# A change to a kernel

A Trainium2 kernel in Tile. Each change is traced through the code before it is run; then its result is given, and at the end why.

## The inputs

From the reference program:

~~~python
D_MODEL = 1024
BATCH = 1
SEQ = 1024
DEPTH = 1
GRID_W = 64
CTX_LEN = 256
N_MOD = 6
FNET_GROUPS = 8
FNET_GROUP_DIM = 64
FNET_WIDTH = FNET_GROUPS * FNET_GROUP_DIM
RET_HEADS = 8
RET_DK = 64
RET_DV = 64
RET_QK_WIDTH = RET_HEADS * RET_DK
RET_V_WIDTH = RET_HEADS * RET_DV
RET_CHUNK = 128
RET_DECAY_BASE = 5.0
IN_WIDTH = FNET_WIDTH + 2 * RET_QK_WIDTH + 2 * RET_V_WIDTH
IN_SPLITS = (FNET_WIDTH, FNET_WIDTH + RET_QK_WIDTH, FNET_WIDTH + 2 * RET_QK_WIDTH,
             FNET_WIDTH + 2 * RET_QK_WIDTH + RET_V_WIDTH)
MIX_WIDTH = FNET_WIDTH + RET_V_WIDTH
ROPE_BASE = 10000.0
N_EXPERTS = 32
TOP_K = 4
D_EXPERT = D_MODEL
SWIGLU_LIMIT = 7.0
SWIGLU_ALPHA = 1.702
MOE_BLOCK = 128
NORM_EPS = 1e-6
kernel_name = "hybrid_fnet_retention_moe_dit"
_first_inputs = setup_inputs
_narrow_inputs = setup_inputs
~~~

The reference program's inputs, by name, type and shape:

~~~text
x: float32 [1, 1024, 1024]
c: float32 [1, 1024]
ctx: float32 [1, 256, 1024]
c_ctx: float32 [1024]
mod_w: float32 [1, 1024, 6144]
mod_b: float32 [1, 6144]
norm_w: float32 [1, 2, 1024]
w_in: float32 [1, 1024, 2560]
w_out: float32 [1, 1024, 1024]
ret_decay: float32 [1, 2, 8]
ret_norm_w: float32 [1, 512]
router_w: float32 [1, 1024, 32]
router_b: float32 [1, 32]
expert_w1: float32 [1, 32, 1024, 2048]
expert_b1: float32 [1, 32, 2048]
expert_w2: float32 [1, 32, 1024, 1024]
expert_b2: float32 [1, 32, 1024]
final_norm_w: float32 [1024]
~~~

## The kernel

This version passes the check below. Parts that the changes do not touch are left out, as marked.

~~~python
from collections import defaultdict, deque
from contextlib import ExitStack
import numpy as np
import concourse.bass as bass
import concourse.tile as tile
from concourse import mybir
F32 = mybir.dt.float32
F32R = mybir.dt.float32r
BF = mybir.dt.bfloat16
I32 = mybir.dt.int32
U32 = mybir.dt.uint32
AF = mybir.ActivationFunctionType
OP = mybir.AluOpType
AX = mybir.AxisListType
PS = bass.MemoryType.PSUM
EPS = 1e-6
D = 1024
NT = 8
NCT = 2
NE = 32
# ... lines 21 to 27 left out
ALPHA = 1.702
NRAW = 5
def whole(r):
    return 2 if CAPS[r] <= 140 else 1
BY_LOAD = [192, 176, 168, 162, 162, 156, 152, 150, 148, 146, 142, 140, 138, 136, 134, 132,
           130, 128, 128, 126, 122, 120, 118, 114, 112, 110, 108, 108, 104, 104, 92, 84]
ORDER = list(range(32))
CAPS = [BY_LOAD[q] for q in ORDER]
CMAX = max(BY_LOAD)
C7 = float(7.0 * ALPHA / (1.0 + np.exp(-7.0 * ALPHA)))
MAXB = 64
LN2 = float(np.log(2.0))
def constants():
# ... lines 41 to 53 left out
    cc, sc = np.cos(a) / 256, np.sin(a) / 256
    c["chan"] = np.stack([np.block([[cc, z], [z, cc]]), np.block([[sc, z], [z, sc]])], axis=1)
    pos = np.arange(1024)
# ... lines 57 to 63 left out
    misc = np.zeros((128, 5, 128))
# ... lines 65 to 70 left out
    cols = np.zeros((128, 8))
# ... lines 72 to 76 left out
    cols[:, 5] = i % 32
    cols[:, 6] = 1024 + i
    cols[:, 7] = i
    caps = np.asarray(CAPS)[i % 32]
# ... lines 81 to 91 stand in the diff
        self.nc, self.tc, self.T = nc, tc, T
        self.dump, self.upto = dump, upto
    def dumpt(self, name, t):
        if self.dump is not None and name in self.dump:
# ... lines 96 to 108 left out
    def build(self):
        nc, tc, T = self.nc, self.tc, self.T
        with ExitStack() as es:
            const = es.enter_context(tc.tile_pool(name="const", bufs=1))
# ... lines 113 to 115 left out
            nc.sync.dma_start(sc[:, :, 1], T["c_ctx"].rearrange("(p k) -> p k", k=8))
            self.sc = sc
            misc = const.tile([128, 5, 128], F32, name="misc")
            nc.scalar.dma_start(misc, T["misc"])
# ... lines 120 to 127 stand in the diff
            self.m5c = const.tile([128, 8], F32, name="m5c")
# ... lines 129 to 147 stand in the diff
        nc, tc, T = self.nc, self.tc, self.T
        ident, cols, misc = self.ident, self.cols, self.misc
        with ExitStack() as es:
            p1 = es.enter_context(tc.tile_pool(name="p1", bufs=1))
            up = es.enter_context(tc.tile_pool(name="up", bufs=1))
            sm = es.enter_context(tc.tile_pool(name="sm", bufs=2))
            pm = es.enter_context(tc.tile_pool(name="pm", bufs=4, space=PS))
            pt = es.enter_context(tc.tile_pool(name="pt", bufs=2, space=PS))
            po = es.enter_context(tc.tile_pool(name="po", bufs=2, space=PS))
            with tc.manual_schedule():
                self.mixing(p1, up, sm, pm, pt, po)
    def mixing(self, p1, up, sm, pm, pt, po):
        nc, T = self.nc, self.T
        ident, cols, misc = self.ident, self.cols, self.misc
        def unit(dt=F32):
            return up.tile([128, 512], dt, name="u", bufs=NU)
# ... lines 164 to 167 left out
        def bank(pool=pm, name="mm"):
            return pool.tile([128, 512], F32, name=name)
# ... lines 170 to 173 left out
        def a4(ap):
            return ap.rearrange("p (a n) -> p a n", a=4)
        def wide(col, n):
            return col.unsqueeze(2).to_broadcast([128, col.shape[1], n])
# ... lines 178 to 184 left out
        slots, fill = defaultdict(list), deque()
        self.tick, self.credit, self.rate = 0, 0.0, 0.0
        def at(n, f):
            slots[self.tick + n].append(f)
# ... lines 189 to 208 left out
        def product(ps, lhs, rhs, late=0):
# ... lines 210 to 233 left out
        def stream(src, use, gate=99):
# ... lines 235 to 254 left out
        def weights(src, gate, scale=None, order=range(8)):
# ... lines 256 to 259 left out
                    def upper():
                        p.append(unit(F32R))
                        if s is None:
                            nc.scalar.activation(p[0], raw, AF.Copy)
                        else:
                            nc.scalar.activation(p[0], raw, AF.Copy, scale=s)
                    def lower():
                        hi, lo = p[0], half()
                        if s is None:
                            nc.vector.tensor_sub(lo, raw, hi)
                        else:
                            nc.vector.scalar_tensor_tensor(lo, raw, s, hi, op0=OP.mult, op1=OP.subtract)
                        got.append((hi, lo))
# ... lines 273 to 281 left out
        nc.scalar.dma_start(lg, bcast(T["ret_decay"], 0, 16))
        rows = p1.tile([68, 128], F32, name="rows")
        for name, r0, n in (("mod_b", 0, 48), ("norm_w", 48, 16), ("ret_norm_w", 64, 4)):
            nc.scalar.dma_start(rows[r0:r0 + n, :], bass.AP(tensor=T[name].tensor, offset=T[name].offset, ap=[[128, n], [1, 128]]))
# ... lines 286 to 291 stand in the diff
        nc.vector.tensor_copy(scr[:, :, 0:2], sc)
        nc.vector.tensor_sub(scr[:, :, 2:4], sc, scr[:, :, 0:2])
        sel = p1.tile([4, 2], F32, name="sel")
        nc.vector.tensor_add(sel, ident[0:4, 0:2], ident[0:4, 2:4])
        ps = bank(pt, "tr")
# ... lines 297 to 302 left out
        xT = [[None, None] for _ in range(8)]
        cT = [None] * 4
        src = {}
        def load(t):
            src[t] = pair()
            row = T["x"][0, t * 128:(t + 1) * 128, :] if t < NT else T["ctx"][0, (t - NT) * 128:(t - NT + 1) * 128, :]
            for hf in range(2):
                nc.sync.dma_start(src[t][hf], row[:, hf * 512:(hf + 1) * 512])
# ... lines 311 to 373 left out
                    stage["ps"] = pm.tile([4, 512], F32, name="mm")
# ... lines 375 to 391 left out
        mcol = po.tile([128, 16, 2], F32, name="po")
# ... lines 393 to 450 left out
        modc = p1.tile([128, 4, 8], F32, name="modc")
# ... lines 452 to 454 left out
                ps = pt.tile([128, 4], F32, name="tr")
# ... lines 456 to 486 left out
        def turn4(x, evac):
            ps = bank(pt, "tr")
            for a in range(4):
                nc.tensor.transpose(ps[:, a * 128:(a + 1) * 128], x[:, a * 128:(a + 1) * 128], ident)
            return evac(ps)
        rope = p1.tile([128, NT, 2, 32], F32, name="rope")
        nc.scalar.dma_start(rope, T["rope"])
        rw = p1.tile([128, 8, NE], F32, name="rw")
        nc.scalar.dma_start(rw, T["router_w"][0].rearrange("(k p) n -> p k n", p=128))
        rb = p1.tile([128, NE], F32, name="rb")
# ... lines 497 to 585 left out
        order = [NT, NT + 1] + list(range(NT))
# ... lines 587 to 702 left out
        for t in range(NT - 1, -1, -1):
# ... lines 704 to 708 left out
            gs[t] = unit()
            nc.scalar.activation(gs[t], ps, AF.Silu)
        begin(wf, 4, 0.2, 40)
# ... lines 712 to 717 stand in the diff
                if q is None or q[2] != 99:
                    break
                fill.remove(q)
                q[1]()
            nc.vector.tensor_mul(modc[:, 2, :], modc[:, 2, :], colv[:, 56:64])
            nc.vector.tensor_copy(self.m5c, modc[:, 3, :])
        def spread(c, hf):
# ... lines 725 to 731 stand in the diff
        for t in (0, 4, 1, 5, 2, 6, 3, 7):
            ps = proj(wf, t)
# ... lines 734 to 767 left out
        for ct in range(4):
            cs = slice(ct * 128, (ct + 1) * 128)
            U, V = unit(), unit()
            for par in range(2):
                ps = bank()
                product(ps, [(eo[k, par][0][:, cs], eo[k, par][1][:, cs]) for k in range(4)], dft[4 * par:4 * par + 4])
                nc.scalar.activation(U[:, par * 256:par * 256 + 256], ps[:, 0:256], AF.Copy)
                nc.vector.tensor_copy(V[:, par * 256:par * 256 + 256], ps[:, 256:512])
# ... lines 776 to 781 stand in the diff
        for ct in range(4):
            nc.vector.tensor_copy(fr[ct][1][:, 0:1], ps[:, ct:ct + 1])
# ... lines 784 to 789 left out
        def norm2(t, x):
            h2 = pair()
            rs = self.rms(sm, x, pair2())
            for hf in range(2):
# ... lines 794 to 810 stand in the diff
        def again(t):
# ... lines 812 to 817 stand in the diff
                again(t + 1)
            c0 = (t % 4) * 128
# ... lines 820 to 822 left out
            for hf in range(2):
# ... lines 824 to 828 left out
                nc.vector.tensor_add(x[hf], x[hf], tmp)
                nc.sync.dma_start(self.acc[t * 128:(t + 1) * 128, hf * 512:(hf + 1) * 512], x[hf])
# ... lines 831 to 971 stand in the diff
        nc.vector.tensor_copy(dst[..., 0], src)
        nc.vector.tensor_sub(r1, src, dst[..., 0])
        nc.vector.tensor_copy(dst[..., 1], r1)
        nc.vector.tensor_sub(dst[..., 2], r1, dst[..., 1])
# ... lines 976 to 993 stand in the diff
            for t in range(NT):
                a = self.ep.tile([128, D], F32, name="rows")
                nc.sync.dma_start(a, self.acc[t * 128:(t + 1) * 128, :])
                o = self.ep.tile([128, D], F32, name="orow", bufs=2)
                ss = self.es_.tile([128, 3], F32, name="ss")
                nc.scalar.activation(o, a, AF.Square, accum_out=ss[:, 0:1])
# ... lines 1000 to 1009 stand in the diff
                return
# ... lines 1011 to 1022 stand in the diff
        def upper(g, a):
            if g < len(G):
                parts[g, a] = self.upper(raw[g, a], G[g][1] < 4)
        def lower(g, a):
            if g < len(G):
# ... lines 1028 to 1063 stand in the diff
                rows[r, b] = self.ep.tile([128, D], F32, name="rows")
                nc.gpsimd.indirect_dma_start(out=rows[r, b][0:m, :], out_offset=None, in_=self.Hd, in_offset=bass.IndirectOffsetOnAxis(ap=idx[0:m, :], axis=0))
        def turn(r):
# ... lines 1067 to 1069 left out
            X[r] = self.ep.tile([128, 8, 2 * n], F32R, name="xT", bufs=1)
# ... lines 1071 to 1082 left out
        def finish(r):
# ... lines 1084 to 1086 left out
            def step(b, m, idx, gate, h):
                if h == 0:
                    out[b] = self.ep.tile([128, D], F32, name="orow", bufs=2)
                ps = self.px.tile([128, 4, 128], F32, name="px")
                for k in range(4):
                    nc.tensor.transpose(ps[0:m, k, :], Y[r][:, 4 * h + k, b * 128:b * 128 + m], self.ident)
                def rest():
                    nc.scalar.activation(out[b][0:m, h * 512:(h + 1) * 512], ps[0:m].rearrange("p a n -> p (a n)"), AF.Copy, scale=gate[0:m, :])
                    if h:
                        nc.gpsimd.indirect_dma_start(out=self.acc, out_offset=bass.IndirectOffsetOnAxis(ap=idx[0:m, :], axis=0), in_=out[b][0:m, :], in_offset=None, compute_op=OP.add)
# ... lines 1097 to 1122 stand in the diff
                af = self.ep.tile([128, 8, n], F32, name="af", bufs=1)
                side = finish(r - 1)
            if c == 4:
                Y[r] = self.ep.tile([128, 8, n], F32, name="yT", bufs=1)
            def second(ps, i, j, ks):
                first, last = 0 in ks, 7 in ks
# ... lines 1129 to 1135 left out
            for a in range(2):
                rest = [side.pop(0)() for _ in range(min(len(side), 2 if c >= 4 else 1))]
                if len(pss) <= a:
                    pss.append(self.ph.tile([128, 2, 512], F32, name="ph"))
# ... lines 1140 to 1146 left out
                        pss.append(self.ph.tile([128, 2, 512], F32, name="ph"))
# ... lines 1148 to 1169 left out
                late = stages[2:]
# ... lines 1171 to 1173 left out
                    for j in (0, 1):
                        second(pss[0], j, j, range(6, 8))
                    side = turn(r + 1)
# ... lines 1177 to 1182 stand in the diff
                sels[r + 4] = select(r + 4)
            if c == 5 and r + 2 < NE:
                gather(r + 2)
# ... lines 1186 to 1195 left out
        ps = self.px.tile([128, 4, 128], F32, name="px")
# ... lines 1197 to 1221 left out
    def yout(self, ps, j0, yT, n, bias, parted=4):
# ... lines 1223 to 1239 left out
    def upper(self, raw, pairs):
        hi = self.wp.tile(list(raw.shape), F32R, name="hi", bufs=5)
        self.nc.scalar.activation(self.views(hi, pairs, True), self.views(raw, pairs, False), AF.Copy)
        return hi
    def lower(self, raw, hi, pairs):
        lo = self.wp.tile(list(raw.shape), BF, name="lo", bufs=4)
        self.nc.vector.tensor_sub(self.views(lo, pairs, True), self.views(raw, pairs, False), self.views(hi, pairs, True))
        return hi, lo
# ... lines 1248 to 1255 left out
        nc, T = self.nc, self.T
        xT, blocks = fetched
        w1 = T["expert_w1"][0][bass.ds(e, 1)].rearrange("a (k p) n -> (a p) k n", p=128)
        w2 = T["expert_w2"][0][bass.ds(e, 1)].rearrange("a (k p) n -> (a p) k n", p=128)
        def load(src, c, pairs):
            out = []
            for a in range(2):
                raw = self.wp.tile([128, 4, 512], F32, name="raw", bufs=NRAW)
                nc.sync.dma_start(raw, src[:, 4 * a:4 * a + 4, c * 512:(c + 1) * 512])
                out.append(self.lower(raw, self.upper(raw, pairs), pairs))
            return out
# ... lines 1267 to 1271 left out
                ps = self.ph.tile([128, 2, 512], F32, name="ph")
# ... lines 1273 to 1280 left out
                ps = self.ph.tile([128, 2, 512], F32, name="ph")
# ... lines 1282 to 1285 left out
        for b, (m, idx, inf) in enumerate(blocks):
            o = self.ep.tile([128, D], F32, name="orow", bufs=2)
            for g in range(2):
                ps = self.px.tile([128, 4, 128], F32, name="px")
# ... lines 1290 to 1294 left out
        nc, cols = self.nc, self.cols
        xT = self.ep.tile([128, 8, 2 * n], F32R, name="xT", bufs=1)
        ip = self.px.tile([128, 8], F32, name="px")
        for t in range(NT):
            nc.tensor.matmul(ip[:, 0:6], sel[:, t, :], aux(t), start=t == 0, stop=t == NT - 1)
        inf = self.es_.tile([128, 8], F32, name="info")
        idx = self.es_.tile([128, 1], I32, name="idxo")
# ... lines 1302 to 1307 left out
        rows = self.ep.tile([128, D], F32, name="rows")
# ... lines 1309 to 1312 left out
    def overflow(self):
        nc, tc, T = self.nc, self.tc, self.T
        cnt = nc.values_load(self.nblk[0:1, 0:1], min_val=0, max_val=MAXB)
        with tc.For_i(0, cnt, 1) as b:
            par = self.es_.tile([128, 4], F32, name="par")
            nc.sync.dma_start(par, self.tab[bass.ds(b, 1), :].to_broadcast([128, 4]))
# ... lines 1319 to 1325 stand in the diff
                nc.vector.tensor_mul(tmp, src, oh[:, None, :].to_broadcast([128, NT, NE]))
                nc.vector.tensor_reduce(pc[:, i, :], tmp, axis=AX.X, op=OP.add)
            nc.vector.tensor_scalar(pc[:, 0, :], pc[:, 0, :], par[:, 1:2], None, op0=OP.subtract)
# ... lines 1329 to 1343 stand in the diff
def kernel(**inputs):
    import concourse.bacc as bacc
# ... lines 1346 to 1348 left out
    T = {n: nc.dram_tensor(f"in_{n}_dram", arrays[f"in_{n}_dram"].shape, F32, kind="ExternalInput").ap() for n in INPUTS}
    for n, a in constants().items():
        arrays[f"const_{n}"] = a
        T[n] = nc.dram_tensor(f"const_{n}", a.shape, F32, kind="ExternalInput").ap()
# ... lines 1353 to 1357 left out
~~~

## The check

Each version is built for the chip and then run in the instruction-level simulator with its race detector on. The run must end, and the outputs must be finite and agree with the reference within bounds. A version can fail by a data race, a semaphore race, a deadlock, NaN or inf, wrong values, a read of memory that it has not written, or a refusal by the build. The simulator fills memory that was never written with NaN and refuses most reads of bytes that still belong to an earlier tile. Tile gives a tile its slot at its first write; tiles of one tag take their slots in the order in which the code first writes them, while other ready work may be reordered; a deadlock over slots is found when the kernel is built.

## Change 1, to the kernel above

~~~diff
--- before.py
+++ after.py
@@ -81,11 +81,7 @@
     cols = np.concatenate([cols, caps[:, None], i[:, None] + 1024, i[:, None] + 1152], axis=1)
     c["cols"] = cols
     c["caps"] = np.tile(np.asarray(CAPS)[None], (128, 1))
-    rows = np.zeros((128, 3, 256))
-    rows[:, 0] = 1 + np.arange(256)[None]
-    rows[:, 1] = np.arange(256)[None] % 32
-    rows[:, 2] = np.tile(ORDER, 8)[None]
-    c["rows"] = rows
+    c["rows"] = np.tile(np.concatenate([np.arange(32), 1 + np.arange(CMAX), np.tile(ORDER, 4)])[None], (128, 1))
     return {k: np.ascontiguousarray(v, dtype=np.float32) for k, v in c.items()}
 class K:
     def __init__(self, nc, tc, T, dump=None, upto=None):
@@ -120,8 +116,9 @@
             cols = const.tile([128, 11], F32, name="cols")
             nc.scalar.dma_start(cols, T["cols"])
             self.misc, self.cols = misc, cols
-            self.iota = const.tile([128, NE], F32, name="iota")
-            nc.scalar.dma_start(self.iota, T["rows"][:, 1, 0:NE])
+            rows = const.tile([128, NE + CMAX + 128], F32, name="rows")
+            nc.scalar.dma_start(rows, T["rows"])
+            self.iota, self.places, self.order = rows[:, 0:NE], rows[:, NE:NE + CMAX], rows[:, NE + CMAX:]
             self.mhalf = const.tile([128, 8], F32, name="mhalf")
             nc.vector.memset(self.mhalf, -0.5)
             self.ident = misc[:, 0, :]
@@ -129,19 +126,16 @@
             self.M = const.tile([128, NT, NE], BF, name="M")
             self.G = const.tile([128, NT, NE], F32, name="G")
             self.Mc = const.tile([128, NT + 1, NE], BF, name="Mc")
+            self.onb = const.tile([128, 128], BF, name="onb")
+            self.tri = const.tile([128, 128], BF, name="tri")
             dram = es.enter_context(tc.tile_pool(name="dram", bufs=1, space=bass.MemoryType.DRAM))
             self.Hd = dram.tile([1280, D], F32, name="Hd")
             self.acc = dram.tile([1280, D], F32, name="acc")
+            self.biasd = dram.tile([128, NE, 24], F32, name="biasd")
             self.tab = dram.tile([128, 4], F32, name="tab")
             self.tabi = dram.tile([128, 1], I32, name="tabi")
             self.mixer()
             if self.upto == "mixer":
-                return
-            self.late = es.enter_context(tc.tile_pool(name="late", bufs=1))
-            self.rowsc = self.late.tile([128, 3, 256], F32, name="rowsc")
-            nc.scalar.dma_start(self.rowsc, T["rows"])
-            self.routing()
-            if self.upto == "routing":
                 return
             self.moe()
     def mixer(self):
@@ -286,6 +280,8 @@
         ones = p1.tile([128, 128], F32, name="ones")
         nc.gpsimd.memset(ones, 1.0)
         nc.gpsimd.memset(self.Mc[:, 0, :], 0.0)
+        nc.gpsimd.memset(self.onb, 1.0)
+        nc.gpsimd.tensor_copy(self.tri, misc[:, 3, :])
         sc = self.sc
         nc.scalar.activation(sc, sc, AF.Silu)
         scr = p1.tile([128, 8, 4], F32R, name="scr")
@@ -712,6 +708,7 @@
         dft = weights(T["dft"], 4)
         eo, zlo = {}, {}
         diag = {}
+        rsum = p1.tile([128, NE], F32, name="rsum")
         def ended():
             while loads or fill:
                 q = waiting()
@@ -725,7 +722,37 @@
             d = diag[c, hf] = unit()
             for q in range(4):
                 nc.vector.tensor_scalar(d[:, q * 128:(q + 1) * 128], ident, modc[:, c, 4 * hf + q:4 * hf + q + 1], None, op0=OP.mult)
+        bx = []
+        def bload():
+            for ap, n in ((T["expert_b1"][0], 4), (T["expert_b2"][0], 2)):
+                for q in range(n):
+                    bx.append(unit())
+                    nc.scalar.dma_start(bx[-1][0:NE, :], ap[:, q * 512:(q + 1) * 512])
+        def biases():
+            ps = [bank(pt, "tr").rearrange("p (j e) -> p j e", e=NE) for _ in range(2)]
+            for j in range(24):
+                if j < 16:
+                    jj = j % 8
+                    u = bx[jj // 2][0:NE, jj % 2 * 256 + j // 8:jj % 2 * 256 + 256:2]
+                else:
+                    u = bx[j // 4][0:NE, j % 4 * 128:j % 4 * 128 + 128]
+                nc.tensor.transpose(ps[j // 16][:, j % 16, :], u, ident[0:NE, 0:NE])
+            for q in range(2):
+                es = slice(16 * q, 16 * q + 16)
+                dst = unit()[:, 0:384].rearrange("p (e j) -> p e j", e=16)
+                dj = dst.rearrange("p e j -> p j e")
+                nc.scalar.activation(dj[:, 0:8, :], ps[0][:, 0:8, es], AF.Copy)
+                nc.vector.tensor_scalar(dj[:, 8:16, :], ps[0][:, 8:16, es], 1.0, None, op0=OP.add)
+                nc.vector.scalar_tensor_tensor(dj[:, 16:24, :], ps[1][:, 0:8, es], ALPHA, self.m5c.unsqueeze(2).to_broadcast([128, 8, 16]), op0=OP.mult, op1=OP.mult)
+                nc.sync.dma_start(self.biasd[:, es, :], dst)
+        def router():
+            u = unit()[:, 0:256].rearrange("p (k e) -> p k e", k=8)
+            nc.vector.tensor_mul(u, rw, wide(modc[:, 1, :], NE))
+            nc.vector.tensor_reduce(rsum, u.rearrange("p k e -> p e k"), axis=AX.X, op=OP.add)
+            nc.vector.tensor_mul(rw, rw, wide(modc[:, 2, :], NE))
+        at(10, bload)
         at(13, ended)
+        at(14, router)
         for c in range(3):
             for hf in range(2):
                 at(18 + 5 * (2 * c + hf), lambda c=c, hf=hf: spread(c, hf))
@@ -776,6 +803,10 @@
             nc.vector.tensor_copy(nyq[:, ct:ct + 1], V[:, 0:1])
             nc.vector.memset(V[:, 0:1], 0.0)
             at(2, lambda ct=ct, U=U, V=V: channels(ct, U, V))
+        biases()
+        ps = bank(po, "po")
+        nc.tensor.matmul(ps[:, 0:NE], ones, rsum, start=True, stop=True)
+        nc.vector.tensor_add(rb, rb, ps[:, 0:NE])
         flush()
         ps = pm.tile([128, 4], F32, name="mm")
         nc.tensor.matmul(ps, chan[:, 0, :], nyq, start=True, stop=True)
@@ -794,17 +825,17 @@
                 nc.vector.scalar_tensor_tensor(h2[hf], x[hf], rs, modr[2][hf], op0=OP.mult, op1=OP.mult)
                 nc.vector.tensor_add(h2[hf], h2[hf], modr[1][hf])
                 nc.sync.dma_start(self.Hd[t * 128:(t + 1) * 128, hf * 512:(hf + 1) * 512], h2[hf])
-            h2T = [None, None]
+            xT = [None, None]
             def turn(g):
                 def evac(ps):
-                    h2T[g] = a4(unit())
-                    nc.scalar.activation(h2T[g], a4(ps), AF.Copy)
-                turn4(h2[g], evac)
+                    xT[g] = a4(unit())
+                    nc.scalar.activation(xT[g], a4(ps), AF.Copy)
+                turn4(x[g], evac)
             def route():
                 lps = bank(po, "po")[:, 0:NE]
                 for k in range(8):
-                    nc.tensor.matmul(lps, h2T[k // 4][:, k % 4, :], rw[:, k, :], start=k == 0, stop=k == 7)
-                self.top4(t, lps, rb, sm)
+                    nc.tensor.matmul(lps, xT[k // 4][:, k % 4, :], rw[:, k, :], start=k == 0, stop=k == 7)
+                self.top4(t, lps, rs, rb, sm)
             for n, f in ((5, lambda: turn(0)), (6, lambda: turn(1)), (8, route)):
                 at(n, f)
         xs = {}
@@ -812,6 +843,11 @@
             xs[t] = pair()
             for hf in range(2):
                 nc.scalar.dma_start(xs[t][hf], T["x"][0, t * 128:(t + 1) * 128, hf * 512:(hf + 1) * 512])
+        z = unit()
+        nc.gpsimd.memset(z, 0.0)
+        for dst in (self.Hd, self.acc):
+            for a in range(4):
+                nc.scalar.dma_start(dst[1024 + a // 2 * 128:1152 + a // 2 * 128, (a % 2) * 512:(a % 2) * 512 + 512], z)
         again(0)
         for t in range(NT):
             if t + 1 < NT:
@@ -831,141 +867,125 @@
             norm2(t, x)
         flush()
         self.dumpt("G", self.G)
-    def top4(self, t, lps, rb, sm):
+    def top4(self, t, lps, rs, rb, sm):
         nc = self.nc
         lo = sm.tile([128, NE], F32, name="lo")
-        nc.vector.tensor_add(lo, lps, rb)
+        nc.vector.scalar_tensor_tensor(lo, lps, rs, rb, op0=OP.mult, op1=OP.add)
         v8 = sm.tile([128, 8], F32, name="v8")
         i8 = sm.tile([128, 8], U32, name="i8")
         nc.vector.max(v8, lo)
         nc.vector.max_index(i8, v8, lo)
         i8f = sm.tile([128, 4], F32, name="i8f")
         nc.vector.tensor_copy(i8f, i8[:, 0:4])
+        oh = sm.tile([128, 4, NE], F32, name="oh")
+        nc.vector.tensor_tensor(oh, self.iota[:, None, :].to_broadcast([128, 4, NE]), i8f.unsqueeze(2).to_broadcast([128, 4, NE]), op=OP.is_equal)
+        mf = sm.tile([128, NE], F32, name="mf")
+        nc.vector.tensor_reduce(mf, oh.rearrange("p k e -> p e k"), axis=AX.X, op=OP.add)
+        nc.vector.tensor_copy(self.M[:, t, :], mf)
+        nc.vector.tensor_add(self.Mc[:, t + 1, :], self.Mc[:, t, :], mf)
         nv = sm.tile([128, 3], F32, name="nv")
         nc.vector.tensor_scalar(nv[:, 0:1], v8[:, 0:1], -1.0, None, op0=OP.mult)
         e4 = sm.tile([128, 4], F32, name="e4")
         nc.scalar.activation(e4, v8[:, 0:4], AF.Exp, bias=nv[:, 0:1], accum_out=nv[:, 1:2])
         nc.vector.reciprocal(nv[:, 2:3], nv[:, 1:2])
         nc.vector.tensor_scalar(e4, e4, nv[:, 2:3], None, op0=OP.mult)
-        oh = sm.tile([128, 4, NE], F32, name="oh")
-        nc.vector.tensor_tensor(oh, self.iota[:, None, :].to_broadcast([128, 4, NE]), i8f.unsqueeze(2).to_broadcast([128, 4, NE]), op=OP.is_equal)
-        mf = sm.tile([128, NE], F32, name="mf")
-        nc.vector.tensor_reduce(mf, oh.rearrange("p k e -> p e k"), axis=AX.X, op=OP.add)
-        nc.vector.tensor_copy(self.M[:, t, :], mf)
         nc.vector.tensor_mul(oh, oh, e4.unsqueeze(2).to_broadcast([128, 4, NE]))
         nc.vector.tensor_reduce(self.G[:, t, :], oh.rearrange("p k e -> p e k"), axis=AX.X, op=OP.add)
-        nc.vector.tensor_add(self.Mc[:, t + 1, :], self.Mc[:, t, :], self.M[:, t, :])
-    def routing(self):
-        nc, tc, T = self.nc, self.tc, self.T
-        const, misc, cols = self.late, self.misc, self.cols
-        ident = self.ident
+    def routing(self, rp):
+        nc, T = self.nc, self.T
+        const, misc, cols, ident = self.late, self.misc, self.cols, self.ident
         self.prk = const.tile([128, NT, NE], F32, name="prk")
         self.grk = const.tile([128, NT, NE], F32, name="grk")
         self.aux = const.tile([128, NT, NE, 6], BF, name="aux")
         self.eid = const.tile([1, NE], I32, name="eid")
-        self.bias = const.tile([128, 24, NE], F32, name="bias")
         self.nblk = const.tile([1, 1], I32, name="nblk")
-        with ExitStack() as es:
-            rp = es.enter_context(tc.tile_pool(name="rp", bufs=1))
-            ps = es.enter_context(tc.tile_pool(name="rps", bufs=4, space=PS))
-            psb = es.enter_context(tc.tile_pool(name="rpb", bufs=1, space=PS))
-            tri = rp.tile([128, 128], BF, name="tri")
-            nc.vector.tensor_copy(tri, misc[:, 3, :])
-            onb = rp.tile([128, 128], BF, name="onb")
-            nc.vector.memset(onb, 1.0)
-            b1 = rp.tile([NE, 2 * D], F32, name="b1")
-            nc.scalar.dma_start(b1, T["expert_b1"][0])
-            b2 = rp.tile([NE, D], F32, name="b2")
-            nc.scalar.dma_start(b2, T["expert_b2"][0])
-            mc4 = rp.tile([128, 4, NE], BF, name="mc4")
-            nc.vector.tensor_copy(mc4, self.Mc[:, NT:NT + 1, :].to_broadcast([128, 4, NE]))
-            cnt = ps.tile([128, 512], F32, name="q")
-            nc.tensor.matmul(cnt[:, 0:NE], onb, self.Mc[:, NT, :], start=True, stop=True)
-            cntc = ps.tile([128, 512], F32, name="q")
-            nc.tensor.matmul(cntc[:, 0:1], mc4.rearrange("p a e -> p (a e)"), onb[:, 0:1], start=True, stop=True)
-            pos = ps.tile([128, 512], F32, name="q")
-            nc.tensor.matmul(pos[:, 0:256], tri, self.M.rearrange("p t e -> p (t e)"), start=True, stop=False)
-            nc.tensor.matmul(pos[:, 0:256], onb, self.Mc[:, 0:NT, :].rearrange("p t e -> p (t e)"), start=False, stop=True)
-            key = rp.tile([128, NE], F32, name="key")
-            nc.vector.scalar_tensor_tensor(key, cnt[:, 0:NE], 32.0, self.rowsc[:, 1, 0:NE], op0=OP.mult, op1=OP.subtract)
-            keyc = rp.tile([128, 3], F32, name="keyc")
-            nc.vector.scalar_tensor_tensor(keyc[:, 0:1], cntc[:, 0:1], 32.0, cols[:, 5:6], op0=OP.mult, op1=OP.subtract)
-            scr = rp.tile([128, NE], F32, name="scr")
-            nc.vector.tensor_scalar(scr, key, keyc[:, 0:1], None, op0=OP.is_gt, op1=OP.add, accum_out=keyc[:, 1:2])
-            R = rp.tile([128, 128], F32, name="R")
-            nc.vector.scalar_tensor_tensor(R, self.rowsc[:, 2, 0:128], keyc[:, 1:2], misc[:, 4, :], op0=OP.is_equal, op1=OP.mult)
-            pm = rp.tile([128, NT, NE], F32, name="pm")
-            nc.vector.scalar_tensor_tensor(pm.rearrange("p t e -> p (t e)"), pos[:, 0:256], 1.0, self.M.rearrange("p t e -> p (t e)"), op0=OP.add, op1=OP.mult)
-            er = ps.tile([128, 512], F32, name="q")
-            nc.tensor.matmul(er[0:1, 0:NE], cols[0:NE, 5:6], R[0:NE, 0:NE], start=True, stop=True)
-            nc.vector.tensor_copy(self.eid, er[0:1, 0:NE])
-            for src, dst in ((pm, self.prk), (self.G, self.grk)):
-                pt = ps.tile([128, 512], F32, name="q")
-                for g in range(2):
-                    nc.tensor.transpose(pt[:, g * 128:(g + 1) * 128], src[:, 4 * g:4 * g + 4, :].rearrange("p t e -> p (t e)"), ident)
-                sT = rp.tile([128, 256], F32, name="sT", bufs=2)
-                nc.scalar.activation(sT, pt[:, 0:256], AF.Copy)
-                pr = ps.tile([128, 512], F32, name="q")
-                for g in range(2):
-                    nc.tensor.matmul(pr[:, g * 128:(g + 1) * 128], sT[:, g * 128:(g + 1) * 128], R, start=g == 0, stop=True, skip_group_check=True)
-                nc.vector.tensor_copy(dst.rearrange("p t e -> p (t e)"), pr[:, 0:256])
-            for t in range(NT):
-                nc.gpsimd.memset(self.aux[:, t, :, 0], 128.0 * t)
-            nc.gpsimd.memset(self.aux[:, :, :, 2], 1.0)
-            nc.gpsimd.tensor_copy(self.aux[:, :, :, 1], cols[:, 7:8].unsqueeze(2).to_broadcast([128, NT, NE]))
-            nc.vector.tensor_scalar(self.grk, self.grk, 1.0 / ALPHA, None, op0=OP.mult)
-            self.parts3(self.aux[:, :, :, 3:6], self.grk, rp)
-            bp = psb.tile([128, 2, 512], F32, name="bp")
-            for j in range(24):
-                if j < 16:
-                    src = b1[:, (j % 8) * 256 + j // 8:(j % 8 + 1) * 256:2]
-                else:
-                    src = b2[:, (j - 16) * 128:(j - 15) * 128]
-                nc.tensor.matmul(bp[:, j // 16, (j % 16) * NE:(j % 16 + 1) * NE], src, R[0:NE, 0:NE], start=j % 16 == 0, stop=True, skip_group_check=True)
-            nc.scalar.activation(self.bias[:, 0:8, :].rearrange("p j r -> p (j r)"), bp[:, 0, 0:256], AF.Copy)
-            nc.vector.tensor_scalar(self.bias[:, 8:16, :].rearrange("p j r -> p (j r)"), bp[:, 0, 256:512], 1.0, None, op0=OP.add)
-            nc.vector.scalar_tensor_tensor(self.bias[:, 16:24, :], bp[:, 1, 0:256].rearrange("p (j r) -> p j r", j=8), ALPHA, self.m5c.unsqueeze(2).to_broadcast([128, 8, NE]), op0=OP.mult, op1=OP.mult)
-            nb = rp.tile([NE, 4], F32, name="nb")
-            er2 = ps.tile([128, 512], F32, name="q")
-            cc = rp.tile([128, 1], F32, name="cc")
-            nc.vector.tensor_copy(cc, cntc[:, 0:1])
-            nc.tensor.matmul(er2[0:NE, 0:1], R[0:NE, 0:NE], cc[0:NE, :], start=True, stop=True)
-            nc.vector.tensor_sub(nb[:, 0:1], er2[0:NE, 0:1], cols[0:NE, 8:9])
-            t128 = rp.tile([NE, 8], F32, name="t128")
-            nc.vector.tensor_scalar(t128, self.rowsc[0:NE, 0, 0:8], 128.0, -128.0, op0=OP.mult, op1=OP.add)
-            nc.vector.tensor_scalar(t128, t128, nb[:, 0:1], None, op0=OP.is_lt, op1=OP.add, accum_out=nb[:, 1:2])
-            tri32 = rp.tile([NE, NE], F32, name="tri32")
-            nc.vector.tensor_add(tri32, misc[0:NE, 3, 0:NE], ident[0:NE, 0:NE])
-            nbw = rp.tile([NE, 128], F32, name="nbw")
-            nc.vector.tensor_copy(nbw, nb[:, 1:2].to_broadcast([NE, 128]))
-            cum = ps.tile([128, 512], F32, name="q")
-            nc.tensor.matmul(cum[:, 0:NE], nbw, tri32, start=True, stop=True)
-            eib = ps.tile([128, 512], F32, name="q")
-            ecol = rp.tile([NE, 128], F32, name="ecol")
-            nc.vector.tensor_copy(ecol, cols[0:NE, 5:6].to_broadcast([NE, 128]))
-            nc.tensor.matmul(eib[:, 0:NE], ecol, R[0:NE, 0:NE], start=True, stop=True)
-            cumi = rp.tile([128, NE + 1], F32, name="cumi")
-            nc.vector.memset(cumi[:, 0:1], 0.0)
-            nc.vector.tensor_copy(cumi[:, 1:], cum[:, 0:NE])
-            nc.vector.tensor_copy(self.nblk, cumi[0:1, NE:NE + 1])
-            tb = rp.tile([128, 4], F32, name="tb")
-            nc.vector.tensor_scalar(scr, cumi[:, 1:], cols[:, 7:8], None, op0=OP.is_le, op1=OP.add, accum_out=tb[:, 0:1])
-            ohr = rp.tile([128, NE], F32, name="ohr")
-            nc.vector.tensor_scalar(ohr, self.rowsc[:, 1, 0:NE], tb[:, 0:1], None, op0=OP.is_equal)
-            bs = rp.tile([128, NE], F32, name="bs")
-            nc.vector.tensor_scalar(bs, cumi[:, 0:NE], cols[:, 7:8], -128.0, op0=OP.subtract, op1=OP.mult)
-            capr = rp.tile([128, NE], F32, name="capr")
-            nc.scalar.dma_start(capr, T["caps"])
-            nc.vector.tensor_add(bs, bs, capr)
-            nc.vector.tensor_mul(bs, bs, ohr)
-            nc.vector.tensor_reduce(tb[:, 1:2], bs, axis=AX.X, op=OP.add)
-            nc.vector.tensor_mul(scr, eib[:, 0:NE], ohr)
-            nc.vector.tensor_reduce(tb[:, 2:3], scr, axis=AX.X, op=OP.add)
-            nc.vector.memset(tb[:, 3:4], 0.0)
-            nc.scalar.dma_start(self.tab, tb)
-            tbi = rp.tile([128, 1], I32, name="tbi")
-            nc.vector.tensor_copy(tbi, tb[:, 2:3])
-            nc.scalar.dma_start(self.tabi, tbi)
+        spare = self.wp.tile([128, 512], F32, name="raw", bufs=NRAW)
+        capr = rp.tile([128, NE], F32, name="capr")
+        nc.gpsimd.dma_start(capr, T["caps"])
+        for t in range(NT):
+            nc.gpsimd.memset(self.aux[:, t, :, 0], 128.0 * t)
+        nc.gpsimd.memset(self.aux[:, :, :, 2], 1.0)
+        nc.gpsimd.tensor_copy(self.aux[:, :, :, 1], cols[:, 7:8].unsqueeze(2).to_broadcast([128, NT, NE]))
+        onb, tri = self.onb, self.tri
+        mc4 = rp.tile([128, 4, NE], BF, name="mc4")
+        nc.vector.tensor_copy(mc4, self.Mc[:, NT:NT + 1, :].to_broadcast([128, 4, NE]))
+        pq = self.ph.tile([128, 2, 512], F32, name="ph")
+        cnt, cntc = pq[:, 0, :], pq[:, 1, :]
+        nc.tensor.matmul(cnt[:, 0:NE], onb, self.Mc[:, NT, :], start=True, stop=True)
+        nc.tensor.matmul(cntc[:, 0:1], mc4.rearrange("p a e -> p (a e)"), onb[:, 0:1], start=True, stop=True)
+        pr = self.ph.tile([128, 2, 512], F32, name="ph")
+        pos = pr[:, 0, :]
+        nc.tensor.matmul(pos[:, 0:256], tri, self.M.rearrange("p t e -> p (t e)"), start=True, stop=False)
+        nc.tensor.matmul(pos[:, 0:256], onb, self.Mc[:, 0:NT, :].rearrange("p t e -> p (t e)"), start=False, stop=True)
+        key = rp.tile([128, NE], F32, name="key")
+        nc.vector.scalar_tensor_tensor(key, cnt[:, 0:NE], 32.0, self.iota, op0=OP.mult, op1=OP.subtract)
+        keyc = rp.tile([128, 3], F32, name="keyc")
+        nc.vector.scalar_tensor_tensor(keyc[:, 0:1], cntc[:, 0:1], 32.0, cols[:, 5:6], op0=OP.mult, op1=OP.subtract)
+        scr = rp.tile([128, NE], F32, name="scr")
+        nc.vector.tensor_scalar(scr, key, keyc[:, 0:1], None, op0=OP.is_gt, op1=OP.add, accum_out=keyc[:, 1:2])
+        R = rp.tile([128, 128], F32, name="R")
+        nc.vector.scalar_tensor_tensor(R, self.order, keyc[:, 1:2], misc[:, 4, :], op0=OP.is_equal, op1=OP.mult)
+        er = pr[:, 1, :]
+        nc.tensor.matmul(er[0:1, 0:NE], cols[0:NE, 5:6], R[0:NE, 0:NE], start=True, stop=True)
+        nc.vector.tensor_copy(self.eid, er[0:1, 0:NE])
+        pm = rp.tile([128, NT, NE], F32, name="pm")
+        nc.vector.scalar_tensor_tensor(pm.rearrange("p t e -> p (t e)"), pos[:, 0:256], 1.0, self.M.rearrange("p t e -> p (t e)"), op0=OP.add, op1=OP.mult)
+        def ranked(src, sT, put):
+            ps = self.ph.tile([128, 2, 512], F32, name="ph")
+            for g in range(2):
+                nc.tensor.transpose(ps[:, 0, g * 128:(g + 1) * 128], src[:, 4 * g:4 * g + 4, :].rearrange("p t e -> p (t e)"), ident)
+            nc.scalar.activation(sT, ps[:, 0, 0:256], AF.Copy)
+            for g in range(2):
+                nc.tensor.matmul(ps[:, 1, g * 128:(g + 1) * 128], sT[:, g * 128:(g + 1) * 128], R, start=g == 0, stop=True, skip_group_check=True)
+            put(ps[:, 1, 0:256].rearrange("p (t e) -> p t e", t=NT))
+        ranked(pm, spare[:, 0:256], lambda ps: nc.vector.tensor_copy(self.prk, ps))
+        yield
+        ranked(self.G, spare[:, 256:512], lambda ps: nc.vector.tensor_scalar(self.grk, ps, 1.0 / ALPHA, None, op0=OP.mult))
+        self.parts3(self.aux[:, :, :, 3:6], self.grk, rp)
+        cc = rp.tile([128, 1], F32, name="cc")
+        nc.vector.tensor_copy(cc, cntc[:, 0:1])
+        yield
+        nb = rp.tile([NE, 4], F32, name="nb")
+        er2 = self.px.tile([128, 4, 128], F32, name="px")
+        nc.tensor.matmul(er2[0:NE, 0, 0:1], R[0:NE, 0:NE], cc[0:NE, :], start=True, stop=True)
+        ecol = rp.tile([NE, 128], F32, name="ecol")
+        nc.vector.tensor_copy(ecol, cols[0:NE, 5:6].to_broadcast([NE, 128]))
+        eib = self.px.tile([128, 4, 128], F32, name="px")
+        nc.tensor.matmul(eib[:, 0, 0:NE], ecol, R[0:NE, 0:NE], start=True, stop=True)
+        nc.vector.tensor_sub(nb[:, 0:1], er2[0:NE, 0, 0:1], cols[0:NE, 8:9])
+        ebr = rp.tile([128, NE], F32, name="ebr")
+        nc.vector.tensor_copy(ebr, eib[:, 0, 0:NE])
+        t128 = rp.tile([NE, 8], F32, name="t128")
+        nc.vector.tensor_scalar(t128, self.places[0:NE, 0:8], 128.0, -128.0, op0=OP.mult, op1=OP.add)
+        nc.vector.tensor_scalar(t128, t128, nb[:, 0:1], None, op0=OP.is_lt, op1=OP.add, accum_out=nb[:, 1:2])
+        tri32 = rp.tile([NE, NE], F32, name="tri32")
+        nc.vector.tensor_add(tri32, misc[0:NE, 3, 0:NE], ident[0:NE, 0:NE])
+        nbw = rp.tile([NE, 128], F32, name="nbw")
+        nc.vector.tensor_copy(nbw, nb[:, 1:2].to_broadcast([NE, 128]))
+        yield
+        cum = self.px.tile([128, 4, 128], F32, name="px")
+        nc.tensor.matmul(cum[:, 0, 0:NE], nbw, tri32, start=True, stop=True)
+        cumi = rp.tile([128, NE + 1], F32, name="cumi")
+        nc.vector.memset(cumi[:, 0:1], 0.0)
+        nc.vector.tensor_copy(cumi[:, 1:], cum[:, 0, 0:NE])
+        nc.vector.tensor_copy(self.nblk, cumi[0:1, NE:NE + 1])
+        tb = rp.tile([128, 4], F32, name="tb")
+        nc.vector.tensor_scalar(scr, cumi[:, 1:], cols[:, 7:8], None, op0=OP.is_le, op1=OP.add, accum_out=tb[:, 0:1])
+        ohr = rp.tile([128, NE], F32, name="ohr")
+        nc.vector.tensor_scalar(ohr, self.iota, tb[:, 0:1], None, op0=OP.is_equal)
+        bs = rp.tile([128, NE], F32, name="bs")
+        nc.vector.tensor_scalar(bs, cumi[:, 0:NE], cols[:, 7:8], -128.0, op0=OP.subtract, op1=OP.mult)
+        nc.vector.tensor_add(bs, bs, capr)
+        nc.vector.tensor_mul(bs, bs, ohr)
+        nc.vector.tensor_reduce(tb[:, 1:2], bs, axis=AX.X, op=OP.add)
+        nc.vector.tensor_mul(scr, ebr, ohr)
+        nc.vector.tensor_reduce(tb[:, 2:3], scr, axis=AX.X, op=OP.add)
+        nc.vector.memset(tb[:, 3:4], 0.0)
+        nc.scalar.dma_start(self.tab, tb)
+        tbi = rp.tile([128, 1], I32, name="tbi")
+        nc.vector.tensor_copy(tbi, tb[:, 2:3])
+        nc.scalar.dma_start(self.tabi, tbi)
+        yield
     def parts3(self, dst, src, pool):
         nc = self.nc
         r1 = pool.tile(list(src.shape), F32, name="r1")
@@ -976,18 +996,15 @@
     def moe(self):
         nc, tc, T = self.nc, self.tc, self.T
         with ExitStack() as es:
+            self.late = es.enter_context(tc.tile_pool(name="late", bufs=1))
             self.wp = es.enter_context(tc.tile_pool(name="wp", bufs=1))
             self.ep = es.enter_context(tc.tile_pool(name="ep", bufs=2))
             self.es_ = es.enter_context(tc.tile_pool(name="esm", bufs=2))
             self.px = es.enter_context(tc.tile_pool(name="px", bufs=2, space=PS))
             self.ph = es.enter_context(tc.tile_pool(name="ph", bufs=3, space=PS))
-            z = self.ep.tile([128, D], F32, name="rows")
-            nc.vector.memset(z, 0.0)
-            for a in range(2):
-                nc.scalar.dma_start(self.Hd[1024 + a * 128:1152 + a * 128, :], z)
-                nc.scalar.dma_start(self.acc[1024 + a * 128:1152 + a * 128, :], z)
+            rp = es.enter_context(tc.tile_pool(name="rp", bufs=1))
             with tc.manual_schedule():
-                self.experts()
+                self.experts(self.routing(rp))
             self.overflow()
             fin = self.wp.tile([128, D], F32, name="lo", bufs=4)
             nc.scalar.dma_start(fin, bass.AP(tensor=T["final_norm_w"].tensor, offset=T["final_norm_w"].offset, ap=[[0, 128], [1, D]]))
@@ -1000,10 +1017,10 @@
                 self.rstd(ss[:, 1:2], ss[:, 0:1], D)
                 nc.vector.scalar_tensor_tensor(o, a, ss[:, 1:2], fin, op0=OP.mult, op1=OP.mult)
                 nc.sync.dma_start(T["out"][0, t * 128:(t + 1) * 128, :], o)
-    def experts(self):
+    def experts(self, routing):
         nc, T = self.nc, self.T
         G = [(r, c) for r in range(NE) for c in range(6)]
-        raw, full, parts, info, X, A, Y, pend = {}, {}, {}, {}, {}, {}, {}, []
+        raw, full, parts, info, B, X, A, Y, pend = {}, {}, {}, {}, {}, {}, {}, {}, []
         reg = {}
         def load(g):
             if g >= len(G):
@@ -1011,12 +1028,15 @@
             r, c = G[g]
             if c == 0:
                 reg[r] = nc.sync.value_load(self.eid[0:1, r:r + 1], min_val=0, max_val=NE - 1)
+                B[r] = self.es_.tile([128, 24], F32, name="bias", bufs=3)
             e = reg[r]
             src = T["expert_w1" if c < 4 else "expert_w2"][0][bass.ds(e, 1)].rearrange("a (k p) n -> (a p) k n", p=128)
             c0, m = (c * 512, 512) if c < 4 else ((c - 4) * 512, 512 - 128 * whole(r))
             for a in range(2):
                 raw[g, a] = self.wp.tile([128, 4, m], F32, name="raw", bufs=NRAW)
                 nc.sync.dma_start(raw[g, a], src[:, 4 * a:4 * a + 4, c0:c0 + m])
+            if c == 0:
+                nc.sync.dma_start(B[r], self.biasd[:, bass.ds(e, 1), :].rearrange("p a j -> p (a j)"))
             if m < 512:
                 full[g] = self.wp.tile([128, 8, 512 - m], F32, name="full", bufs=2)
                 nc.sync.dma_start(full[g], src[:, :, c0 + m:c0 + 512])
@@ -1028,36 +1048,43 @@
                 parts[g, a] = self.lower(raw.pop((g, a)), parts[g, a], G[g][1] < 4)
         def width(r):
             return max(CAPS[r - r % 2:r - r % 2 + 2]) if r > 1 else CAPS[r]
-        def select(r):
+        def select(r, engine=nc.gpsimd, sel=None):
             w = width(r)
-            sel = self.ep.tile([128, NT, CMAX], BF, name="sel", bufs=3)
+            if sel is None:
+                sel = self.ep.tile([128, NT, CMAX], BF, name="sel", bufs=3)
             for t in range(NT):
-                nc.gpsimd.tensor_scalar(sel[:, t, 0:w], self.rowsc[:, 0, 0:w], self.prk[:, t, r:r + 1], None, op0=OP.is_equal)
+                engine.tensor_scalar(sel[:, t, 0:w], self.places[:, 0:w], self.prk[:, t, r:r + 1], None, op0=OP.is_equal)
             return sel
-        def batch(rs, sels):
+        def batch(rs, sels, lo=0, hi=6, inf=None):
             w = width(rs[0])
             ip = self.px.tile([128, 2, 2, 8], F32, name="px")
-            inf = self.es_.tile([128, 2, 2, 8], F32, name="inf", bufs=3)
-            idx = self.es_.tile([128, 2, 2], I32, name="idx", bufs=3)
+            if inf is None:
+                inf = self.es_.tile([128, 2, 2, 8], F32, name="inf", bufs=3)
             k = len(rs)
             first = True
             for b in range((w + 127) // 128):
                 m = min(128, w - 128 * b)
                 for i, r in enumerate(rs):
                     for t in range(NT):
-                        nc.tensor.matmul(ip[0:m, i, b, 0:6], sels[i][:, t, b * 128:b * 128 + m], self.aux[:, t, r, :], start=first, stop=t == NT - 1, skip_group_check=True)
+                        nc.tensor.matmul(ip[0:m, i, b, lo:hi], sels[i][:, t, b * 128:b * 128 + m], self.aux[:, t, r, lo:hi], start=first, stop=t == NT - 1, skip_group_check=True)
                         first = False
+            if not lo:
+                idx = self.es_.tile([128, 2, 2], I32, name="idx", bufs=3)
             for b in range((w + 127) // 128):
                 m = min(128, w - 128 * b)
                 f = inf[0:m, 0:k, b, :]
-                nc.vector.tensor_copy(f[:, :, 0:6], ip[0:m, 0:k, b, 0:6])
-                nc.vector.tensor_scalar(f[:, :, 6], f[:, :, 2], 1.0, self.cols[0:m, 9 + b:10 + b], op0=OP.subtract, op1=OP.mult)
-                nc.vector.tensor_sub(f[:, :, 6], f[:, :, 0], f[:, :, 6])
-                nc.vector.tensor_add(idx[0:m, 0:k, b], f[:, :, 6], f[:, :, 1])
-                nc.vector.tensor_add(f[:, :, 7], f[:, :, 3], f[:, :, 4])
-                nc.vector.tensor_add(f[:, :, 7], f[:, :, 7], f[:, :, 5])
-            for i, r in enumerate(rs):
-                info[r] = [(min(128, CAPS[r] - b * 128), idx[:, i, b:b + 1], inf[:, i, b, 7:8]) for b in range((CAPS[r] + 127) // 128)]
+                nc.vector.tensor_copy(f[:, :, lo:hi], ip[0:m, 0:k, b, lo:hi])
+                if not lo:
+                    nc.vector.tensor_scalar(f[:, :, 6], f[:, :, 2], 1.0, self.cols[0:m, 9 + b:10 + b], op0=OP.subtract, op1=OP.mult)
+                    nc.vector.tensor_sub(f[:, :, 6], f[:, :, 0], f[:, :, 6])
+                    nc.vector.tensor_add(idx[0:m, 0:k, b], f[:, :, 6], f[:, :, 1])
+                if hi > 3:
+                    nc.vector.tensor_add(f[:, :, 7], f[:, :, 3], f[:, :, 4])
+                    nc.vector.tensor_add(f[:, :, 7], f[:, :, 7], f[:, :, 5])
+            if not lo:
+                for i, r in enumerate(rs):
+                    info[r] = [(min(128, CAPS[r] - b * 128), idx[:, i, b:b + 1], inf[:, i, b, 7:8]) for b in range((CAPS[r] + 127) // 128)]
+            return inf
         rows = {}
         def gather(r):
             for b, (m, idx, gate) in enumerate(info[r]):
@@ -1097,26 +1124,31 @@
                 return rest
             return [lambda b=b, m=m, idx=idx, gate=gate, h=h: step(b, m, idx, gate, h) for b, (m, idx, gate) in enumerate(info[r]) for h in range(2)]
         sels = {}
+        sel = self.wp.tile([128, NT, CMAX], BF, name="raw", bufs=NRAW)
+        next(routing)
         for g in range(3):
             load(g)
-        sels[0] = select(0)
-        batch([0], [sels[0]])
+        sels[0] = select(0, nc.vector, sel)
+        inf = batch([0], [sels[0]], 0, 3)
         gather(0)
+        next(routing)
+        batch([0], [sels[0]], 3, 6, inf)
+        upper(0, 0)
+        lower(0, 0)
+        upper(0, 1)
         for r in (1, 2, 3):
             sels[r] = select(r)
-        for g, a in ((0, 0), (0, 1), (1, 0)):
-            upper(g, a)
-        lower(0, 0)
-        lower(0, 1)
-        batch([1], [sels[1]])
         for st in turn(0):
             st()()
+        lower(0, 1)
+        upper(1, 0)
+        batch([1], [sels[1]])
         gather(1)
         late = []
         for g, (r, c) in enumerate(G):
             n = CAPS[r]
             nw = whole(r)
-            bias = lambda j, r=r: self.bias[:, j, r:r + 1]
+            bias = lambda j, r=r: B[r][:, j:j + 1]
             load(g + 3)
             if c == 0:
                 A[r] = self.ep.tile([128, 8, 2 * n], F32R, name="act", bufs=1)
@@ -1177,6 +1209,8 @@
                 if c >= 4:
                     todo = self.yout(pss[a], 4 * (c - 4) + 2 * a, Y[r], n, bias, 4 - nw)
                 pend.append(todo)
+            if r == 0 and c in (1, 2):
+                next(routing)
             if c == 2 and r % 2 == 0 and r + 2 < NE:
                 batch([r + 2, r + 3], [sels[r + 2], sels[r + 3]])
             if c == 3 and r + 4 < NE:
@@ -1319,7 +1353,7 @@
             ei = self.es_.tile([1, 1], I32, name="ei")
             nc.sync.dma_start(ei, self.tabi[bass.ds(b, 1), :])
             oh = self.es_.tile([128, NE], F32, name="oh")
-            nc.vector.tensor_scalar(oh, self.rowsc[:, 1, 0:NE], par[:, 0:1], None, op0=OP.is_equal)
+            nc.vector.tensor_scalar(oh, self.iota, par[:, 0:1], None, op0=OP.is_equal)
             tmp = self.es_.tile([128, NT, NE], F32, name="tmp")
             pc = self.es_.tile([128, 2, NT], F32, name="pc")
             for i, src in enumerate((self.prk, self.grk)):
@@ -1329,15 +1363,13 @@
             aux = self.es_.tile([128, NT, 6], BF, name="auxo")
             nc.vector.tensor_copy(aux[:, :, 0:3], self.aux[:, :, 0, 0:3])
             self.parts3(aux[:, :, 3:6], pc[:, 1, :], self.es_)
-            bt = self.wp.tile([128, 24, NE], F32, name="lo", bufs=4)
-            bo = self.es_.tile([128, 24], F32, name="bo")
-            nc.vector.tensor_mul(bt, self.bias, oh[:, None, :].to_broadcast([128, 24, NE]))
-            nc.vector.tensor_reduce(bo, bt, axis=AX.X, op=OP.add)
             sel = self.ep.tile([128, NT, 128], BF, name="sel", bufs=3)
             for t in range(NT):
-                nc.vector.tensor_scalar(sel[:, t, :], self.rowsc[:, 0, 0:128], pc[:, 0, t:t + 1], None, op0=OP.is_equal)
+                nc.vector.tensor_scalar(sel[:, t, :], self.places[:, 0:128], pc[:, 0, t:t + 1], None, op0=OP.is_equal)
             f = self.fetch(128, sel, lambda t: aux[:, t, :])
             e = nc.sync.value_load(ei[0:1, 0:1], min_val=0, max_val=NE - 1)
+            bo = self.es_.tile([128, 24], F32, name="bias", bufs=3)
+            nc.sync.dma_start(bo, self.biasd[:, bass.ds(e, 1), :].rearrange("p a j -> p (a j)"))
             self.expert(128, e, f, lambda j: bo[:, j:j + 1])
 INPUTS = ["x", "c", "ctx", "c_ctx", "mod_w", "mod_b", "norm_w", "w_in", "w_out", "ret_decay", "ret_norm_w",
           "router_w", "router_b", "expert_w1", "expert_b1", "expert_w2", "expert_b2", "final_norm_w"]
~~~

### Trace

1. The diff, hunk by hunk.
- `constants`: `rows` becomes [128, 32+192+128 = 352].
- `build`: `rows` tile in `const`, with views `iota`, `places`, `order`.
- `build`: `onb`, `tri`, DRAM `biasd`; `rowsc` and the `routing` call go.
- `mixing`: GpSimd writes `onb`, `tri`.
- `mixing`: new `rsum`.
- `bload`, `biases`, `router`: six held units `bx`, two `tr` banks, `rw` scaled in place.
- `biases()` call; a matmul into `po` is added to `rb`.
- `norm2`: transposes `x` in place of `h2`.
- Zero rows of `Hd` and `acc` move to the mixer.
- `top4`: logits scaled by `rs`; mask lines moved up.
- `routing`: now a generator with four yields, using tags `ph`, `px` and `raw` (`spare`).
- `moe`: `late` and `rp` open with the expert pools.
- `experts`/`load`: `B[r]`, tag `bias`, 3 slots.
- `select`, `batch`: engine, tile and column range as arguments.
- Prologue: `sel` under tag `raw`; calls reordered.
- Main loop: `next(routing)` at r=0, c=1 and 2.
- `overflow`: `iota`, `places`, `bo` from `biasd`.

2. Constants. `iota` holds 0..31, `places` 1..192, `order` four copies of `ORDER`. The widest use is `places[:, 0:w]` with w ≤ `CMAX` = 192. All values match the old planes.

3. Bias path. Are the same columns read? For j=0: `bx[0]`, 0:256:2, global 0. For j=11: jj=3, `bx[1]`, 257:512:2, global 769; the old slice began at 3·256+1 = 769. For j=23: `bx[5]`, 384:512, which is `b2` column 896 = 7·128. Each transpose takes [32,128] to [128,32]; 16 of them fill 512 fp32, one bank. `ps[1]` is written at 0:8 and read at 0:8. `dj` covers j 0..24 before the DMA to `biasd`. `m5c` is written in `ended`, set at tick 13. `biasd` is indexed by expert id and read with `bass.ds(e, 1)`, e being that id. `NU` and the tick code are left out, so the cost of six held units cannot be counted.

4. Router algebra. h2 = x·rs·mod2 + mod1, so the logit is rs·(x @ (rw·mod2)) + Σ mod1·rw + rb. `router` at tick 14 forms `u` from the unscaled `rw` first, then scales `rw` by `modc[:, 2, :]`, which `ended` finished at tick 13. The `ones` matmul sums `rsum` over partitions. `scalar_tensor_tensor(lo, lps, rs, rb)` has one PSUM input. The value agrees.

5. Zero rows. a=0..3 gives rows 1024:1152 and 1152:1280, both column halves: all 256 spare rows. `nc.gpsimd.memset(z, 0.0)` precedes the DMAs, and `z` is SBUF.

6. Tag `ph`, 3 slots. `pq`, `pr` and the `ranked(pm)` tile take all three. `ranked(self.G)` needs a fourth. `pq` is held until `tensor_copy(cc, cntc[:, 0:1])`, but `pr` was last read by the `eid` copy and the `pm` line, both before the first yield. A slot is free by then.

7. Yields and `batch`. Four `next` calls meet four `yield`s. `batch(..., 0, 3)` reads `aux` columns 0:3, written by GpSimd in stage one. `batch(..., 3, 6, inf)` follows `parts3`, writes `f[:, :, 7]`, and its fresh `ip` starts with `first = True`. `B[r+1]` is first written at c=3 of expert r, so at most two of three slots are live.

8. Tag `raw`, `NRAW = 5`. The line `sel = self.wp.tile([128, NT, CMAX], BF, name="raw", bufs=NRAW)` stands first, but takes no slot there; the slot comes at the first write. First writes in code order:
- `spare`, by `nc.scalar.activation(sT, ps[:, 0, 0:256], AF.Copy)` in `ranked(pm, ...)`: slot 1.
- `load(0)`: raw[0,0], raw[0,1]: slots 2, 3.
- `load(1)`: raw[1,0], raw[1,1]: slots 4, 5.
- `load(2)`: raw[2,0], raw[2,1]: sixth and seventh, both waiting.
- `select(0, nc.vector, sel)`: eighth.
In the passing version the prologue wrote six `raw` tiles, and only the sync DMA of raw[2,1] stood waiting; `select` used tag `sel`. Now `sel` needs three releases.

9. Who releases, and where do those instructions stand?
- `spare`: last read by the matmuls of `ranked(self.G, spare[:, 256:512], ...)`, traced after the second `next(routing)`. On TensorE they follow the matmuls of `batch([0], [sels[0]], 0, 3)`, which read `sel`.
- raw[0,0]: last read by `tensor_sub` in `lower(0, 0)` on VectorE, traced after `select(0, nc.vector, sel)` on VectorE.
- raw[0,1]: `lower(0, 1)`, VectorE, later still and after `turn(0)`.
- raw[1,0], raw[1,1]: their `lower` calls are not in the prologue at all.
Every release is traced behind the write of `sel` or behind a reader of it on the same engine. The Trainium skill, "PSUM — Partial Sum Buffer", states that the VectorE queue is strict FIFO and that matmuls start and complete in program order, so an engine cannot step past the blocked instruction once the order is the traced one.

10. Can the builder move ready work ahead and open the cycle? By data alone it could: `ranked(self.G)`, `lower(0, 0)` and `lower(0, 1)` do not read `sel`, and hoisting all three frees three slots. But `self.experts(self.routing(rp))` is traced inside `with tc.manual_schedule():`, where the kernel places its work by hand (`side`, `pend`, the yields). The printed lines do not say what that block permits. In the order as printed the cycle is closed: select(0) waits for a `raw` slot, the slot waits for `lower(0, 0)`, and `lower(0, 0)` stands behind select(0) on VectorE; TensorE has the matching loop through `spare`. The early `tile()` call would avoid this only if slots went by call order (sel, spare, raw[0,0], raw[0,1], raw[1,0]), which is not the rule.

11. Space, per partition. `const` grows 1408 − 128 + 512 = 1792 bytes, in both phases. In the expert phase `rowsc` and `bias` go (−6144), `rp` now coexists (about 5.3 KiB: `pm` and `r1` 1024 each, `R`, `ecol`, `nbw` 512 each, the rest small), and `bias` against `bo` adds 96. The net is near +1 KiB. `sel` at 3072 and `spare` at 2048 bytes fit an 8192-byte `raw` slot. The totals cannot be formed from the printed lines.

12. Tag `px`, 2 slots, at r=0, c=1: `er2` and `eib` take both, and both are read by VectorE in the same stage (`tensor_sub`, `tensor_copy(ebr, ...)`). The loop lines around them are left out.

13. Weighing. Values, indices and first writes close in steps 2 to 7. The leading fault is the `raw` slot cycle of steps 8 to 10: eight tiles for five slots, with every release traced behind the eighth. It depends on no timing and would be found at build. Second comes a refusal for space, possible but uncounted. A pass would need three hoists past `select(0, nc.vector, sel)`. The forecast is a deadlock over `raw` slots.

Verdict before the run: it deadlocks (chance of passing: 22 in 100).

### Result

The version deadlocked.

~~~text
DeadlockException: Deadlock detected!
Tile raw_5092 (needed by I-5093, InstDMACopy from kernel.py::1037) is waiting for a slot of tag 'raw' (without tag= or offset=, a tile's tag is its name) of pool 'wp' (bufs=5); all of that tag's slots are held by raw_5033, raw_5083, raw_5085, raw_5088, raw_5090.
If the tiles on a line above must be live at the same time, raise bufs= for their tag or give some of them another tag.
  line 1386, in kernel: with tile.TileContext(nc) as tc:
~~~

## Trying a fix

Steps 8 to 10 found it. `raw_5092` fits raw[2,0] in `load(2)`; the holders, `raw_5033` to `raw_5090`, fit `spare` and the four tiles of `load(0)` and `load(1)`. A repair must write `sel` before the loads take every slot.

~~~diff
--- before.py
+++ after.py
@@ -1127,7 +1127,7 @@
         sel = self.wp.tile([128, NT, CMAX], BF, name="raw", bufs=NRAW)
         next(routing)
+        sels[0] = select(0, nc.vector, sel)
         for g in range(3):
             load(g)
-        sels[0] = select(0, nc.vector, sel)
         inf = batch([0], [sels[0]], 0, 3)
         gather(0)
~~~

The first five writes become `spare`, `sel`, raw[0,0], raw[0,1] and raw[1,0]. The next two tiles take the slots freed by `ranked(self.G, ...)` and the second `batch`, neither of which reads a weight; raw[2,1] takes the slot that `lower(0, 0)` frees. The sync queue now waits earlier, with `B[0]` already issued. A hidden fault in `px` use at c=1, in space or in values remains possible, but the counted prologue closes. Chance of passing: 73 in 100.

The patched version passed the check.

The patched version passes, which confirms the order of first writes; it was not run on a chip. The patch cures the fault and keeps all of the change. It gives up room for early loads: `raw[1, 1]` now waits for a scratch tile's release. "A repair must write `sel` before the loads take every slot" is too strong: giving `sel` its own tag again, as the original had, is another place to mend, untested.

## Why change 1 failed

The rule is the check's: a tile gets its slot at its first write, and tiles of one tag are first written in code order. The same `load(g)` loop stood in the original kernel. There `sel` had its own tag and `spare` did not exist, so only the sixth tile waited, for a `lower(0, 0)` that nothing blocked.

On a chip. The build stops while the instructions are being ordered, so no program exists and nothing reaches a chip.

The trace in hindsight. Step 8 decided it, by ordering first writes rather than `tile()` calls. Step 9 closed the cycle correctly. Step 11 is off: it has "about 5.3 KiB" for `rp`; the printed tiles sum to 4952 bytes unpadded, so the net is +696 bytes. Step 10 rested on a guess about `tc.manual_schedule()`; the result shows that the needed hoists did not happen. Steps 3, 4 and 12 leaned on left-out lines (`NU`, the tick code, the loop body). The patched version keeps those lines and the same pools, so it settles them for the simulator, and it has no space fault.

To carry over. When a scratch tile borrows the tag of a streamed ring of slots, list that tag's tiles in first-write order, count them against `bufs`, and check for each one past the limit that the instruction that frees its slot does not itself have to wait for that tile, whether by standing behind its write or its readers on one engine, through data, or through the slot of another tile.
